# A change to a kernel

A Trainium2 kernel in Tile. Each change is traced through the code before it is run; then its result is given, and at the end why.

## The inputs

From the reference program:

~~~python
D_MODEL = 1024
BATCH = 1
SEQ = 1024
DEPTH = 2
N_MIXERS = 2
CONV_WIDTH = 31
HGRN_HEADS = 8
HGRN_DK = D_MODEL // HGRN_HEADS
HGRN_DV = D_MODEL // HGRN_HEADS
FORGET_DIM = HGRN_HEADS * HGRN_DK
CHUNK = 64
D_FF = 4 * D_MODEL
N_CONV_LAYERS = (DEPTH + 1) // 2
N_HGRN_LAYERS = DEPTH // 2
EPS = 1e-6
kernel_name = "hybrid_conformer_hgrn2_adaln_encoder"
_drawn_inputs = setup_inputs
def setup_inputs(seed: int = 0) -> dict:
    key = jax.random.key(seed)
    ks = jax.random.split(key, 20)
    f32 = jnp.float32
    D = D_MODEL
    def nrm(k, shape, scale):
        return jax.random.normal(k, shape, f32) * scale
    return {
        "x": nrm(ks[0], (BATCH, SEQ, D), 1.0),
        "c": nrm(ks[1], (BATCH, D), 1.0),
        "norm1_g": 1.0 + nrm(ks[2], (DEPTH, D), 0.05),
        "norm2_g": 1.0 + nrm(ks[3], (DEPTH, D), 0.05),
        "ada_w": nrm(ks[4], (DEPTH, D, 6 * D), 0.5 * D ** -0.5),
        "ada_b": nrm(ks[5], (DEPTH, 6 * D), 0.01),
        "mlp_w1": nrm(ks[6], (DEPTH, D, D_FF), D ** -0.5),
        "mlp_w2": nrm(ks[7], (DEPTH, D_FF, D), D_FF ** -0.5),
        "conv_w_in": nrm(ks[8], (N_CONV_LAYERS, D, 2 * D), D ** -0.5),
        "conv_dw_w": nrm(ks[9], (N_CONV_LAYERS, CONV_WIDTH, D), CONV_WIDTH ** -0.5),
        "conv_dw_b": nrm(ks[10], (N_CONV_LAYERS, D), 0.01),
        "conv_ln_g": 1.0 + nrm(ks[11], (N_CONV_LAYERS, D), 0.05),
        "conv_ln_b": nrm(ks[12], (N_CONV_LAYERS, D), 0.01),
        "conv_w_out": nrm(ks[13], (N_CONV_LAYERS, D, D), D ** -0.5),
        "hgrn_w_in": nrm(ks[14], (N_HGRN_LAYERS, D, 5 * D), D ** -0.5),
        "hgrn_lb_logits": nrm(ks[15], (DEPTH, FORGET_DIM), 0.5),
        "hgrn_gn_g": 1.0 + nrm(ks[16], (N_HGRN_LAYERS, D), 0.05),
        "hgrn_w_out": nrm(ks[17], (N_HGRN_LAYERS, D, D), D ** -0.5),
        "final_g": 1.0 + nrm(ks[18], (D,), 0.05),
    }
def setup_inputs(seed=0):
    import zlib
    import numpy as np
    out = dict(_drawn_inputs(seed))
    spreads = {}
    factors = {'norm1_g': 3.638,
     'conv_dw_b': 8.0,
     'conv_ln_g': 4.896,
     'conv_ln_b': 8.0,
     'hgrn_lb_logits': 6.935,
     'hgrn_gn_g': 6.413}
    for name, (base, spread) in spreads.items():
        noise = np.random.default_rng([zlib.crc32(name.encode()), seed]).standard_normal(out[name].shape)
        drawn = base * np.exp(spread * noise) if base else spread * noise
        out[name] = __import__('jax').numpy.asarray(drawn.astype(out[name].dtype))
    for name, factor in factors.items():
        out[name] = (out[name] * factor).astype(out[name].dtype)
    return out
~~~

## The kernel

This version passes the check below. Parts that the changes do not touch are left out, as marked.

~~~python
import itertools
import concourse.bass as bass
import numpy as np
from concourse import mybir
F32 = mybir.dt.float32
F32R = mybir.dt.float32r
U8 = mybir.dt.uint8
I32 = mybir.dt.int32
AF = mybir.ActivationFunctionType
ALU = mybir.AluOpType
P = 128
D = 1024
T = 1024
NB = D // P
H = 512
# ... lines 16 to 22 left out
LEVELS = [1, 2, 4, 8, 16, 32, 64]
GATES = [[], [0], [], [1], [], [2], [], [3], [4, 5, 6, 7]]
QUOTA = [5] + [17] * 7 + [5, 10, 10, 10, 10, 10, 13]
NORM = 3
VSPLIT = 72
AT = [(1, 0, 8), (2, 0, 5), (2, 0, 6)]
DN = 202
DV = 172
NWIN = 3
G = 256
NG = D // G
PASS = [range(0, 5), range(5, 8)]
KEPT = [3, 4]
# ... lines 36 to 49 stand in the diff
SN = [(2, 1), (2, 2), (2, 4)]
SQ = [(1, 1), (1, 2), (1, 4)]
KEEP = 3
QT = 256
AW = 8
PW = [("co", 3), ("co", 4)]
_VECS = [("c", 8), ("norm1_g", 16), ("norm2_g", 16), ("conv_dw_b", 8), ("conv_ln_g", 8), ("conv_ln_b", 8),
         ("hgrn_lb_logits", 16), ("hgrn_gn_g", 8), ("final_g", 8)]
VOFF = {}
_o = 0
# ... lines 60 to 63 left out
class K:
    def __init__(self, tc, ins, out):
        self.tc, self.nc, self.ins, self.out = tc, tc.nc, ins, out
        self.uid = self.ndg = 0
        self.pin = self.pins = False
        self.turn = {"acc": 0, "aux": 0}
        self.pq = self.kept = None
    def nm(self, s):
        self.uid += 1
        return f"{s}_{self.uid}"
    def t512(self, s="t"):
        return self.tp.tile([P, H], F32, tag="t", name=self.nm(s))
    def bank(self, tag):
        self.turn[tag] = (self.turn[tag] + 1) % 4
        pool = self.pq if self.pq is not None and self.turn[tag] == 3 else self.pp
        return pool.tile([P, H], F32, tag=tag, name=self.nm(tag))
    def acc(self):
        return self.bank("acc")
    def aux(self):
        return self.bank("aux")
    def plan(self):
# ... lines 85 to 89 left out
        def out(key, w):
            for b in range(NB):
                L.append(((key, b), [col(w, b)], "std" if b >= NB - KEEP else "spill"))
            for b in range(NB - KEEP - 1, -1, -1):
                L.append(((key, b, "again"), [], "again"))
        w_in = w_in.rearrange("(k p) (h n) -> p k h n", p=P, h=2)
        for ps in range(len(PASS)):
            for g in range(NG):
                for k in range(0, NB, 2):
                    L.append((("ci", ps, g, k // 2), [w_in[:, k + i, :, g * G:(g + 1) * G] for i in range(2)], "whole"))
        out("co", i["conv_w_out"][0])
        for l in range(2):
            if l == 1:
                hw = i["hgrn_w_in"][0]
                for h in range(NH + 1):
                    for part in (1, 2, 0):
                        if h < NH:
                            L.append((("hi", h, part), [col(hw, part * NB + h)], "std"))
                    for k in range(2 if h < NH and h % 2 == 0 else 0):
                        c = 3 * D + h * P
                        L.append((("hv", h, k), [rows(hw[k * H:(k + 1) * H, c:c + 2 * P])], "std"))
                    for g in GATES[h]:
                        L.append((("hi", g, 4), [col(hw, 4 * NB + g)], "std"))
                out("ho", i["hgrn_w_out"][0])
            w1 = i["mlp_w1"][l]
            for p in range(NPAIR):
                c = slice(2 * p * P, (2 * p + 2) * P)
                L.append((("w1", l, p), [rows(w1[k * KH * P:(k + 1) * KH * P, c]) for k in range(2)], "pair"))
        self.wlist = L
        self.windex = {e[0]: j for j, e in enumerate(L)}
# ... lines 120 to 125 stand in the diff
        return self.wp.tile([P, 1024], F32, tag="raw", name=self.nm("raw"), bufs=4)
    def fetch(self, upto):
        while self.fnext <= min(upto, len(self.wlist) - 1):
            key, aps, kind = self.wlist[self.fnext]
            self.raws[key] = []
            if kind == "whole":
                raw = self.raw()
                for i, ap in enumerate(aps):
                    self.nc.sync.dma_start(out=raw[:, self.hs(i)].rearrange("p (h n) -> p h n", h=2), in_=ap)
                self.raws[key].append(raw)
                self.fnext += 1
                continue
            for ap in aps:
                raw = self.raw()
                self.nc.sync.dma_start(out=raw.rearrange("p (k n) -> p k n", n=ap.shape[-1]), in_=ap)
                self.raws[key].append(raw)
# ... lines 142 to 149 stand in the diff
                                "pair": self.prep_pair}[kind](key, aps, raws, kind)
            self.wnext += 1
    def wtiles(self, key):
        pool, tag = self.extra.get(key, ("wp", "w"))
        bufs = {} if key in self.extra else {"bufs": 6}
        return [getattr(self, pool).tile([P, 1024], F32R, tag=tag, name=self.nm(t), **bufs) for t in ("wh", "wl")]
    def prep_std(self, key, aps, raws, kind):
        nc = self.nc
        raw = raws[0]
        n = aps[0].shape[-1]
        wh, wl = self.wtiles(key)
        nc.scalar.copy(out=wh, in_=raw)
        eng = nc.gpsimd if key in PW else nc.vector
        eng.tensor_tensor(out=wl, in0=raw, in1=wh.bitcast(F32), op=ALU.subtract)
        if kind == "whole":
            return wh, wl
        if kind == "spill":
            self.wdram[key] = [self.dp.tile([P, 1024], F32, tag=t, name=t) for t in (self.nm("wd"), self.nm("wd"))]
            for d, w in zip(self.wdram[key], (wh, wl)):
                nc.sync.dma_start(out=d, in_=w.bitcast(F32))
        return [(wh[:, k * n:(k + 1) * n], wl[:, k * n:(k + 1) * n]) for k in range(1024 // n)]
    def prep_again(self, key, aps, raws, kind):
        w = self.wtiles(key)
# ... lines 173 to 204 stand in the diff
        return self.wready[key]
    def mm3(self, ps, w, cols, acts, among=None):
        n = len(acts)
        for k in range(n):
            hi, lo = acts[k][:, 0], acts[k][:, 1]
            wh, wl = (t[:, cols] for t in w[k])
            if among and k in among:
                among[k]()
            m = self.nc.tensor.matmul(ps, wh, hi, start=(k == 0), stop=False)
            if among and k in among:
                self.tc.keep_in_program_order(m)
            self.nc.tensor.matmul(ps, wh, lo, start=False, stop=False)
            self.nc.tensor.matmul(ps, wl, hi, start=False, stop=(k == n - 1))
    def mm3_paced(self, ps, w, acts, swap=False):
        n = len(acts)
        for k in range(n):
            hi, lo = acts[k] if swap else (acts[k][:, 0], acts[k][:, 1])
            wh, wl = w[k]
            for i, (a, b) in enumerate(((wh, hi), (wh, lo), (wl, hi))):
                m = self.nc.tensor.matmul(ps, a, b, start=(k == 0 and i == 0), stop=(k == n - 1 and i == 2))
                if self.pin or self.pins and k + i == 0:
                    self.tc.keep_in_program_order(m)
                    self.pin = False
                yield
    def split(self, dst, src, eng=None):
        self.nc.scalar.copy(out=dst[:, 0], in_=src)
        return (eng or self.nc.vector).tensor_tensor(out=dst[:, 1], in0=src, in1=dst[:, 0].bitcast(F32),
                                                     op=ALU.subtract)
    def setup(self):
# ... lines 234 to 247 left out
        self.AB = cp.tile([P, 2, 2, NB], F32, name="AB")
        self.cond = cp.tile([P, NB], F32, name="cond")
# ... lines 250 to 252 left out
    def V(self, name, layer=0):
        o = VOFF[name] + layer * NB
        return self.vec[:, o:o + NB]
    def setup_late(self):
        nc, sp = self.nc, self.sp
# ... lines 258 to 262 left out
        raw = None
        for i in range(n + 2):
            if i % 4 == 0:
                raw = self.raw()
                w = min(4, n + 2 - i) * G
                nc.sync.dma_start(out=raw[:, 0:w], in_=self.ins["dft"][:, i * G:i * G + w])
            src = raw[:, i % 4 * G:i % 4 * G + (G if i < n else DV)]
            hi, lo = (self.F[i][:, e].rearrange("p c f -> p (c f)") if i < n else self.Gm[:, e, i - n] for e in range(2))
            nc.scalar.copy(out=hi, in_=src)
            nc.vector.tensor_tensor(out=lo, in0=src, in1=hi.bitcast(F32), op=ALU.subtract)
        self.W = sp.tile([P, 2, D], F32, name="W")
# ... lines 274 to 281 left out
    def load_masks(self):
        nc = self.nc
        self.masks = self.sp.tile([P, len(LEVELS), P], U8, name="masks", bufs=1)
        st = self.raw()[:, 0:len(LEVELS) * P]
        nc.sync.dma_start(out=st, in_=self.ins["masks"])
        nc.scalar.copy(out=self.masks.rearrange("p l t -> p (l t)"), in_=st)
    def lower_bounds(self):
# ... lines 289 to 293 left out
        nc.vector.tensor_tensor(out=w[:, 0], in0=l0, in1=w[:, 2], op=ALU.subtract)
        nc.vector.tensor_tensor(out=w[:, 1], in0=l1, in1=w[:, 2], op=ALU.subtract)
        nc.scalar.activation(out=e, in_=e, func=AF.Exp)
        nc.vector.tensor_tensor(out=w[:, 2], in0=w[:, 0], in1=w[:, 1], op=ALU.add)
        nc.vector.reciprocal(out=w[:, 2], in_=w[:, 2])
        nc.vector.tensor_tensor(out=w[:, 0], in0=w[:, 0], in1=w[:, 2], op=ALU.mult)
        nc.vector.tensor_tensor(out=w[:, 1], in0=w[:, 1], in1=w[:, 2], op=ALU.mult)
        nc.vector.tensor_tensor(out=w[:, 1], in0=w[:, 0], in1=w[:, 1], op=ALU.add)
        nc.vector.tensor_tensor(out=w[:, 3], in0=w[:, 1], in1=w[:, 0], op=ALU.subtract)
        nc.vector.tensor_scalar(out=w[:, 4], in0=w[:, 3], scalar1=-1.0, scalar2=1.0, op0=ALU.mult, op1=ALU.add)
        self.lb, self.lbc = w[:, 3], w[:, 4]
    def ada_tile(self, bufs):
        if bufs == "raw":
            return self.raw()
        if bufs:
            return self.sp.tile([P, D], F32, tag="aw", name=self.nm("aw"), bufs=bufs)
        return self.hp.tile([P, D], F32, tag="h", name=self.nm("aw"))
    def cond_rows(self, bufs):
        nc = self.nc
        out = self.sp.tile([P, D], F32, tag="cond", name=self.nm("cond"), bufs=1) if bufs else self.ada_tile(bufs)
        if self.kept is not None:
            nc.sync.dma_start(out=out, in_=self.kept.broadcast_to([P, D]))
            return out
        self.kept = self.dp.tile([1, D], F32, name="kept")
        for s in range(2):
            c, v = (self.t512(t)[0:1] for t in ("c", "silu"))
            nc.sync.dma_start(out=c, in_=self.ins["c"][:, self.hs(s)])
            nc.scalar.activation(out=v, in_=c, func=AF.Sigmoid)
            nc.vector.tensor_tensor(out=v, in0=c, in1=v, op=ALU.mult)
            ps = self.acc()
            nc.tensor.matmul(ps, self.ones_m[0:1], v, start=True, stop=True)
# ... lines 325 to 336 stand in the diff
                                                   accum_out=m)
                if layer == 0 and part == 1:
                    self.tc.keep_in_program_order(i)
            else:
                nc.gpsimd.tensor_tensor(out=raw, in0=raw, in1=cond, op=ALU.mult)
                if late:
                    yield
                i = nc.scalar.activation(out=raw, in_=raw, func=AF.Copy, accum_out=m)
                if late:
                    self.tc.keep_in_program_order(i)
            if eng == "vector" or layer == part // 2 == 0:
                self.ada_done(layer, part, m, b, 1)
            elif b == NB - 1:
                self.ada_done(layer, part, self.mod[:, layer, part], 0, NB, nc.gpsimd)
            if not late:
                yield
    def ada_pe(self, layer, part):
        nc = self.nc
        ps = [self.acc() for _ in range(2)]
        for k in range(NB):
            raw = self.ada_tile(0)
            nc.sync.dma_start(out=raw, in_=self.ins["ada_w"][k * P:(k + 1) * P, :])
            for j in range(2):
                m = nc.tensor.matmul(ps[j][0:1], self.cond[:, k:k + 1], raw[:, self.hs(j)],
                                     start=(k == 0), stop=(k == NB - 1))
                self.tc.keep_in_program_order(m)
        rows = []
        for j in range(2):
            row = self.t512("row")[0:1]
            nc.scalar.copy(out=row, in_=ps[j][0:1])
# ... lines 367 to 371 left out
    def ada_done(self, layer, part, src, b, n, eng=None):
# ... lines 373 to 375 left out
        eng = eng or nc.vector
        eng.tensor_tensor(out=m, in0=src, in1=self.adab[:, o:o + n], op=ALU.add)
        if part in (1, 4):
# ... lines 379 to 385 left out
    def adas(self, items, bufs):
        cond = self.cond_rows(bufs)
        for layer, part in items:
# ... lines 389 to 397 left out
        for _ in range(3):
# ... lines 399 to 401 left out
    def newton(self, ps, n=4):
# ... lines 403 to 407 left out
    def spread(self, r, bank=None, pin=False):
# ... lines 409 to 419 left out
    def token_sums(self, ps, sq, pin=False):
# ... lines 421 to 425 left out
    def sumsq(self, srcs, npool=0, late=False):
# ... lines 427 to 429 left out
        for i in sorted(range(len(srcs)), key=lambda i: (i % n, i)):
# ... lines 431 to 435 left out
            eng, acc = (nc.vector, a) if i < n else (nc.gpsimd, pa)
# ... lines 437 to 445 left out
    def hs(self, s):
        return s if isinstance(s, slice) else slice(s * H, (s + 1) * H)
    def stages(self, srcs, npool=0, ps=None, bank=None, pool=None):
        st = {}
        acc = None
        n = srcs[0].shape[-1]
        for i, x in enumerate(srcs):
# ... lines 453 to 455 left out
            if i:
                eng = self.nc.gpsimd if i < npool else self.nc.vector
# ... lines 458 to 460 left out
        def sums():
# ... lines 462 to 466 left out
    def norm_among(self, layer, s, B, at):
        sums, spread, st = self.stages(self.xs(s)[::-1] if s else self.xs(s))
# ... lines 469 to 479 left out
    def mod_split(self, layer, n, b, t):
# ... lines 481 to 483 left out
        i = self.nc.vector.scalar_tensor_tensor(out=h[:, 1], in0=t, scalar=shift, in1=h[:, 0].bitcast(F32),
                                                op0=ALU.add, op1=ALU.subtract)
        return h, i
    def norm_mod(self, layer, n, s, r):
        ts, res = [], []
        for b in range(NB + 2):
            if b < NB:
                t, i = self.mod_scale(layer, n, s, b, r)
                ts.append(t)
                if b:
                    self.tc.keep_in_program_order(i)
            if b >= 2:
                h, i = self.mod_split(layer, n, b - 2, ts[b - 2])
                self.tc.keep_in_program_order(i)
                res.append(h)
        return res
    def pieces(self, pool, tag, bufs):
        t = [pool.tile([P, 2, H], F32, tag=tag, name=self.nm("ts"), bufs=bufs) for _ in range(KH // 2)]
        return [t[k // 2][:, k % 2] for k in range(KH)]
    def two(self):
        return self.sp.tile([P, 2, H], F32, tag="c", name=self.nm("c"), bufs=CB)
    def mlp_norm(self, layer, s, r, B):
        nc, sp = self.nc, self.sp
        pin = self.tc.keep_in_program_order
        shift = self.mod[:, layer, 3]
        sh1, sh2 = ([shift[:, j * KH + k:j * KH + k + 1] for k in range(KH)] for j in range(2))
        def scale(j, dst):
            for k in range(KH):
                b = j * KH + k
                i = nc.vector.scalar_tensor_tensor(out=dst[k], in0=self.x[b][:, self.hs(s)],
                                                   scalar=self.AB[:, layer, 1, b:b + 1], in1=r,
                                                   op0=ALU.mult, op1=ALU.mult)
# ... lines 516 to 563 stand in the diff
            if s:
                self.tc.keep_in_program_order(i)
    def start(self):
        nc = self.nc
        cond = self.cond_rows(AW)
        for s in range(2):
            self.load_x(s)
        scale = self.ada(0, 1, cond, lambda: self.ada_tile(AW), "vector")
        ps = self.aux()
        for s in range(2):
            sums, _, _ = self.stages(self.xs(s), ps=ps[:, 4 * s:], pool=self.sp)
            sums()
        r = self.newton(ps, 8)
        rs = [self.spread(r[:, 4 * s:4 * s + 4], pin=True) for s in range(2)]
        for _ in scale:
            pass
        self.ada_pe(0, 0)
        h = [[self.hp.tile([P, 2, H], F32R, tag="h", name=self.nm("h")) for _ in range(NB)] for _ in range(2)]
        def scale(b, s, c):
            t = self.t512("h")[:, c]
            nc.vector.scalar_tensor_tensor(out=t, in0=self.x[b][:, self.hs(s)][:, c], scalar=self.AB[:, 0, 0, b:b + 1],
                                           in1=rs[s][:, c], op0=ALU.mult, op1=ALU.mult)
            return b, s, c, t
        def split(b, s, c, t):
            bias = self.gcol(0, 0, b)
            hi, lo = (h[s][b][:, e, c] for e in range(2))
            nc.scalar.activation(out=hi, in_=t, func=AF.Identity, bias=bias)
            nc.vector.scalar_tensor_tensor(out=lo, in0=t, scalar=bias, in1=hi.bitcast(F32),
                                           op0=ALU.add, op1=ALU.subtract)
        first = (PASS[0].stop - 4) * P
        self.prep(0)
        parts = [(b, s, c) for b in range(NB) for s, c in ((0, slice(0, H)), (1, slice(0, first)))]
# ... lines 596 to 609 left out
    def conv_in(self, ps, g, h, U):
        nc = self.nc
        banks = {t: self.acc() if i < 3 else self.mbank() for i, t in enumerate(PASS[ps])}
        for kp in range(NB // 2):
            wh, wl = self.weights(("ci", ps, g, kp))
            for k in range(2 * kp, 2 * kp + 2):
                a, b = (w[:, self.hs(k % 2)] for w in (wh, wl))
                for t, bank in banks.items():
                    c = slice(t % 4 * P, (t % 4 + 1) * P)
                    hi, lo = (h[t // 4][k][:, e, c] for e in range(2))
# ... lines 620 to 624 left out
        for t, bank in banks.items():
# ... lines 626 to 638 left out
    def forward(self, s, g, U):
        nc = self.nc
        Y = []
        for j in range(NWIN):
            ps = self.aux()
            ts = [(i, 4 * s + t) for i, (w, t) in enumerate(SHIFTS) if w == j and 0 <= 4 * s + t < NB]
            for c in range(2):
                out = ps[:, c * G:(c + 1) * G]
                for n, (i, t) in enumerate(ts):
                    fh, fl = (self.F[i][:, e, c] for e in range(2))
                    hi, lo = (U[g, t][:, e] for e in range(2))
# ... lines 650 to 663 left out
    def backward(self, s, g, Y, ys, sums):
# ... lines 665 to 673 left out
        for b in range(G // P):
            y = self.yp.tile([P, H], F32, tag="y", name=self.nm("y"))
            n = g * G // P + b
            bias = self.V("conv_dw_b")[:, n:n + 1]
            nc.scalar.activation(out=y, in_=banks[b], func=AF.Identity, bias=bias)
            if n == 1:
                sums.append(self.qp.tile([P, H], F32, tag="sq", name=self.nm("ysum")))
# ... lines 681 to 683 left out
    def conv_norm(self, ys, sums, s, z):
# ... lines 685 to 689 left out
        nc.scalar.copy(out=m, in_=mu)
        a = [None, None]
        for b in sorted(range(NB), key=lambda b: (b % len(CPOOL), b in CPOOL)):
            y = ys[b]
            pool = b in CPOOL
            eng = nc.gpsimd if pool else nc.vector
# ... lines 696 to 705 left out
        ps = self.mbank()
# ... lines 707 to 709 left out
        yield
        ts = []
        pin = self.tc.keep_in_program_order if s else lambda i: None
        def scale(b):
            i = nc.vector.scalar_tensor_tensor(out=ys[b], in0=ys[b], scalar=self.V("conv_ln_g")[:, b:b + 1], in1=r,
                                               op0=ALU.mult, op1=ALU.mult)
            if b:
                pin(i)
            t = self.t512("sg")
            nc.scalar.activation(out=t, in_=ys[b], func=AF.Sigmoid, bias=self.V("conv_ln_b")[:, b:b + 1])
            ts.append(t)
        def swish(b):
            pin(nc.vector.scalar_tensor_tensor(out=ts[b], in0=ys[b], scalar=self.V("conv_ln_b")[:, b:b + 1], in1=ts[b],
                                               op0=ALU.add, op1=ALU.mult))
        def split(b):
            z.append(self.hp.tile([P, 2, H], F32R, tag="h", name=self.nm("z")))
            i = self.split(z[b], ts[b], nc.gpsimd if b % 2 else None)
            if not b % 2:
                pin(i)
        for b in range(NB + 2):
            for n, f in enumerate((scale, swish, split)):
                if 0 <= b - n < NB:
                    f(b - n)
            yield
    def conv_layer(self, h):
        nc, tc = self.nc, self.tc
        z = [[], []]
        with tc.tile_pool(name="y", bufs=2 * NB) as self.yp:
            Y, S, U = [[], []], [[], []], {}
            norm = iter(())
            with tc.tile_pool(name="conv", bufs=1) as self.sp:
# ... lines 741 to 754 stand in the diff
                        go()
                        if prev:
                            F = self.forward(*prev, U)
                        go()
                        go()
                        if prev:
                            self.backward(*prev, F, Y[prev[0]], S[prev[0]])
                            if prev == (0, NG - 1):
                                norm = self.conv_norm(Y[0], S[0], 0, z[0])
                        go()
                        prev = (ps, g)
                F = self.forward(*prev, U)
                self.x = [self.xp.tile([P, T], F32, tag="x", name=self.nm("x")) for _ in range(NB)]
                for s in range(2):
                    self.load_x(s)
                for _ in norm:
                    pass
                self.backward(*prev, F, Y[1], S[1])
            with tc.tile_pool(name="convout", bufs=6) as self.sp:
                norm = self.conv_norm(Y[1], S[1], 1, z[1])
                with tc.high_priority():
                    for _ in range(6):
                        next(norm)
                def step():
                    for _ in range(2):
                        with tc.high_priority():
                            next(norm, None)
# ... lines 782 to 788 stand in the diff
            b = NB - 1 - n if s else n
            w = self.weights((key, b, "again") if s and n >= KEEP else (key, b), 0 if s and n < KEEP else 3)
            ps = self.acc()
            self.mm3(ps, w, slice(0, P), z[s], among.get((n,)))
            self.residual(ps, layer, 2, b, s)
            step()
    def hidden(self, layer, B, step=lambda: None, among={}):
        nc = self.nc
        A = {i: [self.dp.tile([P, T], F32, tag=t, name=t) for t in (self.nm("hid") for _ in range(NT))]
             for i in ORDER2}
        st = {}
        def evict(ps):
            e = self.t512("e")
            nc.scalar.copy(out=e, in_=ps)
            return e
        def put(ps, e, c):
            nc.vector.tensor_tensor(out=c, in0=ps, in1=e, op=ALU.add)
            nc.vector.scalar_tensor_tensor(out=c, in0=c, scalar=0.0, in1=c, op0=ALU.max, op1=ALU.mult)
            return c
        def store(p, i, c):
            nc.sync.dma_start(out=A[i][p // 2][:, self.hs(p % 2)], in_=c)
        def sub(a, b, out=None):
# ... lines 811 to 864 stand in the diff
        return A
    def output(self, layer, A, mid, step=lambda n: None):
        nc = self.nc
        w2 = self.ins["mlp_w2"][layer].rearrange("(t e k p) n -> t k p e n", p=P, k=2, e=2)
        seq = [(i, t) for i in ORDER2 for t in range(NT)]
        last = layer == 1
        NL = len(seq) - (NT if last else 0)
        R, R1 = {}, {}
        raws, sums, ops = {}, {}, {}
        a3 = lambda x: x.rearrange("p (e n) -> p e n", e=2)
        def wload(t, o, k, dst, pin=True):
            i = nc.sync.dma_start(out=a3(dst), in_=w2[t, k][:, :, o * H:(o + 1) * H])
            if pin:
                self.tc.keep_in_program_order(i)
            return dst
        def hold():
            return self.hp.tile([P, T], F32, tag="h", name=self.nm("hold"))
        def aload(i, t, early):
            a = self.raw() if early else self.two().rearrange("p e n -> p (e n)")
            nc.sync.dma_start(out=a, in_=A[i][t])
            return a
        def load(i, t, early=False):
            if i == 1:
                R1[t] = wload(t, 0, 0, hold(), t >= READY)
            elif i == 5:
                R[t] = wload(t, 1, 0, hold())
            raw = {5: (1, 1), 3: (0, 1), 7: (1, 0), 2: (0, 1), 4: (1, 1)}.get(i)
            raws[i, t] = aload(i, t, early), raw and wload(t, *raw, self.raw())
        def add(i, t):
            act, raw = raws.pop((i, t))
            out, a, b, op = {1: (R1.get(t), None, None, None), 5: (R.get(t), R.get(t), raw, ALU.add),
                             6: (R.get(t), R.get(t), R1.get(t), ALU.subtract),
                             3: (R.get(t), raw, R.get(t), ALU.subtract),
                             7: (R1.get(t), R1.get(t), raw, ALU.subtract)}.get(i, (raw, None, None, None))
            if op is not None:
                nc.gpsimd.tensor_tensor(out=out, in0=a, in1=b, op=op)
            sums[i, t] = act, out
        def split2(src, pl, tag, bufs):
            hi, lo = (pl.tile([P, T], F32R, tag=tag, name=self.nm("o"), **bufs) for _ in range(2))
# ... lines 904 to 906 left out
        def split(i, t):
            act, w = sums.pop((i, t))
            ops[i, t] = split2(w, self.wp, "w", {"bufs": 6}), split2(act, self.sp, "hx", {"bufs": 12})
        def products(ps, w, act, k, first, stop, n=H):
            (wh, wl), (hi, lo) = w, act
            for j in range(4):
                c = slice(k * H + j * P, k * H + (j + 1) * P)
                m = nc.tensor.matmul(ps[j], wh[:, c], hi, start=first, stop=False, skip_group_check=True)
                if self.pin:
                    self.tc.keep_in_program_order(m)
                    self.pin = False
                nc.tensor.matmul(ps[j], wh[:, c], lo, start=False, stop=False, skip_group_check=True)
                nc.tensor.matmul(ps[j], wl[:, c], hi, start=False, stop=stop, skip_group_check=True)
# ... lines 920 to 960 left out
        i, W, fs = 4, {}, []
        for q in range(2):
            cols = slice(H + q * QT, H + (q + 1) * QT)
            ps = [(self.aux if q else self.acc)()[:, 0:QT] for _ in range(4)]
            for t in range(NT):
# ... lines 966 to 973 left out
                a = self.sp.tile([P, 2, 2, QT], F32R, tag="hx", name=self.nm("o"), bufs=12)
                src = a3(act)[:, :, q * QT:(q + 1) * QT]
# ... lines 976 to 981 left out
    def hgrn_in(self, hd, h, out, among={}):
        nc = self.nc
        sp = self.sp
# ... lines 985 to 995 left out
        F = [sp.tile([P, T], F32, tag="e4", name=self.nm("F"), bufs=3) for _ in range(2)]
        KK = [sp.tile([P, T], F32, tag="k4", name=self.nm("K"), bufs=5) for _ in range(2)]
# ... lines 998 to 1045 left out
    def scan(self, hd, e):
        nc, sp = self.nc, self.sp
        F, KK, QQ, q, ks, V = (e[n] for n in ("F", "KK", "QQ", "q", "ks", "V"))
        V = V[hd % 2]
# ... lines 1050 to 1058 left out
        A, B = KK
        dec = [(F[0], 0), (F[1], 0)]
        for li, c in enumerate(LEVELS):
# ... lines 1062 to 1089 left out
            A = N
# ... lines 1091 to 1106 left out
            else:
                src = lambda j: self.view(dec[0][0], dec[0][1] + j, [[2 * nb, 2], [2, nb]])
# ... lines 1109 to 1216 left out
        for i, _ in enumerate(scan):
# ... lines 1218 to 1220 left out
    def hgrn_layer(self, h):
# ... lines 1222 to 1225 left out
        gen = self.adas([(1, 2), (1, 4), (1, 3), (1, 5)], "raw")
        V, vals = {}, iter(())
        for hd in range(NH + 1):
            e = {}
            if hd < NH:
                self.M.append(self.xp.tile([P, T], F32, tag="x", name=self.nm("m")))
# ... lines 1232 to 1268 left out
    def finish(self, s, r=None, npool=NB):
        nc = self.nc
        if r is None:
            sums, spread, st = self.stages(self.xs(s))
# ... lines 1273 to 1293 left out
                tc.tile_pool(name="hp", bufs=2 * NB) as self.hp, tc.tile_pool(name="wp", bufs=3) as self.wp, \
# ... lines 1295 to 1312 left out
    def rest(self, z):
        tc, nc = self.tc, self.nc
        B = {}
        with tc.tile_pool(name="mlp0", bufs=1) as self.sp:
            self.lower_bounds()
            gen = self.adas([(0, 5)], "raw")
            self.out_proj("co", z, 0, 1, among=self.norm_among(0, 0, B, OA))
            A = self.hidden(0, B, lambda: next(gen, None), self.norm_among(0, 1, B, OB))
            gen = self.adas([(1, 1), (1, 0)], "raw")
# ... lines 1322 to 1335 left out
    def part2(self, h2):
# ... lines 1337 to 1347 left out
        B = {}
        with tc.tile_pool(name="mlp1", bufs=1) as self.sp:
            self.out_proj("ho", z, 1, 0)
            self.out_proj("ho", z, 1, 1, among=self.norm_among(1, 0, B, OA))
            A = self.hidden(1, B, among=self.norm_among(1, 1, B, OB))
# ... lines 1353 to 1368 left out
    on = f <= DN // 2
    def dft(n, ok, scale=1.0):
# ... lines 1371 to 1386 left out
def kernel(**inputs):
# ... lines 1388 to 1392 left out
    aps = {n: nc.dram_tensor(f"in_{n}", a.shape, mybir.dt.from_np(a.dtype), kind="ExternalInput").ap()
# ... lines 1394 to 1399 left out
~~~

## The check

Each version is built for the chip and then run in the instruction-level simulator with its race detector on. The run must end, and the outputs must be finite and agree with the reference within bounds. A version can fail by a data race, a semaphore race, a deadlock, NaN or inf, wrong values, a read of memory that it has not written, or a refusal by the build. The simulator fills memory that was never written with NaN and refuses most reads of bytes that still belong to an earlier tile. Tile gives a tile its slot at its first write; tiles of one tag take their slots in the order in which the code first writes them, while other ready work may be reordered; a deadlock over slots is found when the kernel is built.

## Change 1, to the kernel above

~~~diff
--- before.py
+++ after.py
@@ -36,14 +36,15 @@
 SHIFTS = [(j, t) for j in range(NWIN) for t in range(-1, 5)
           if any(0 <= P * t + p - DV * j + PAD < DV + KW - 1 for p in range(P))]
 CPOOL = (5, 6, 7)
-OA = [(0, 4), (1, 2), (1, 3)]
-OB = [(0, 1, 3), (1, 1, 2), (1, 1, 3)]
+OA = [(0, 4), (2, 0), (2, 1)]
+OB = [(0, 1, 3), (1, 2, 0), (1, 2, 1)]
 NPAIR = FF // P // 2
 KH = NB // 2
 ORDER = [1, 2, 5, 6, 3, 7, 4]
 CB = 3
 READY = 4
 EARLY = 2
+EORDER = [5, 3, 6, 7, 4]
 ORDER2 = [1, 5, 6, 3, 7, 2, 4]
 NT = NPAIR // 2
 OUTS = {1: [(0, 1)], 5: [(1, 0)], 6: [(0, 0)], 3: [(0, 0)], 7: [(1, 0), (1, 1)], 2: [(0, 1)], 4: [(1, 1)]}
@@ -120,6 +121,7 @@
         self.extra = {("co", b): ("sp", "a") for b in (3, 4)}
         self.wnext = self.fnext = 0
         self.raws = {}
+        self.early = []
         self.wready = {}
         self.wdram = {}
     def raw(self):
@@ -142,8 +144,13 @@
             self.fnext += 1
     def prep(self, upto):
         while self.wnext <= min(upto, len(self.wlist) - 1):
+            key, aps, kind = self.wlist[self.wnext]
+            if kind == "pair" and self.early:
+                return
             self.fetch(self.wnext)
-            key, aps, kind = self.wlist[self.wnext]
+            if kind == "pair" and key[2] == 0:
+                self.prep_early(key[1])
+                continue
             raws = self.raws.pop(key)
             self.wready[key] = {"std": self.prep_std, "spill": self.prep_std, "again": self.prep_again,
                                 "whole": self.prep_std,
@@ -173,32 +180,49 @@
         for t, d in zip(w, self.wdram[key[:2]]):
             self.nc.sync.dma_start(out=t.bitcast(F32), in_=d)
         return [tuple(t[:, k * P:(k + 1) * P] for t in w) for k in range(NB)]
-    def prep_pair(self, key, aps, raws, kind):
+    def pair(self, raws):
         nc = self.nc
         r1, r2 = (r.rearrange("p (k n) -> p k n", n=2 * P) for r in raws)
         a11, a21, a12, a22 = (r[:, :, j * P:(j + 1) * P] for r in (r1, r2) for j in range(2))
         s1 = self.t512("s1").rearrange("p (k n) -> p k n", n=P)
         ops = {}
-        def split(i, a):
+        src = {1: a11, 2: a12, 5: s1, 6: a11, 3: a12, 7: a21, 4: a22}
+        sums = [(s1, a21, a22, ALU.add), (a21, a11, a21, ALU.subtract), (a11, s1, a11, ALU.subtract),
+                (a12, a12, a11, ALU.subtract)]
+        need = {1: 0, 2: 0, 5: 2, 6: 3}
+        def run(i):
+            while 4 - len(sums) < need.get(i, 4):
+                out, a, b, op = sums.pop(0)
+                nc.gpsimd.tensor_tensor(out=out, in0=a, in1=b, op=op)
             w = self.wp.tile([P, 2, KH * P], F32R, tag="w", name=self.nm("wp"), bufs=6)
             hi, lo = (w[:, j].rearrange("p (k n) -> p k n", n=P) for j in range(2))
-            nc.scalar.copy(out=hi, in_=a)
-            nc.vector.tensor_tensor(out=lo, in0=a, in1=hi.bitcast(F32), op=ALU.subtract)
+            nc.scalar.copy(out=hi, in_=src[i])
+            nc.vector.tensor_tensor(out=lo, in0=src[i], in1=hi.bitcast(F32), op=ALU.subtract)
             ops[i] = w
-        def add(out, a, b, op=ALU.subtract):
-            nc.gpsimd.tensor_tensor(out=out, in0=a, in1=b, op=op)
-        split(1, a11)
-        split(2, a12)
-        add(s1, a21, a22, ALU.add)
-        add(a21, a11, a21)
-        split(5, s1)
-        add(a11, s1, a11)
-        split(6, a11)
-        add(a12, a12, a11)
-        split(3, a12)
-        split(7, a21)
-        split(4, a22)
+        return ops, run
+    def prep_pair(self, key, aps, raws, kind):
+        ops, run = self.pair(raws)
+        for i in ORDER:
+            run(i)
         return ops
+    def prep_early(self, layer):
+        self.fetch(self.wnext + EARLY - 1)
+        pairs = []
+        for p in range(EARLY):
+            key = ("w1", layer, p)
+            pairs.append(self.pair(self.raws.pop(key)))
+            self.wready[key] = pairs[p][0]
+        self.wnext += EARLY
+        self.early = [(p, i) for p in range(EARLY) for i in ORDER[:2]] + [(p, i) for i in EORDER for p in range(EARLY)]
+        self.pairs = pairs
+        self.prep_next(2 * EARLY)
+    def prep_next(self, n=1):
+        for _ in range(n):
+            if self.early:
+                p, i = self.early.pop(0)
+                self.pairs[p][1](i)
+                if i == EORDER[-1]:
+                    self.pairs[p] = None
     def weights(self, key, ahead=2):
         if ahead:
             self.prep(self.windex[key] + ahead)
@@ -325,12 +349,21 @@
             nc.scalar.copy(out=out[:, self.hs(s)], in_=ps)
         nc.sync.dma_start(out=self.kept, in_=out[0:1])
         return out
-    def ada(self, layer, part, cond, tile, eng="vector", late=False):
-        nc = self.nc
-        for b in range(NB):
+    def ada(self, layer, part, cond, tile, eng="vector", late=False, ahead=0):
+        nc = self.nc
+        def load(b):
             raw = tile()
             o = (layer * 6 + part) * NB + b
             nc.sync.dma_start(out=raw, in_=self.ins["ada_t"][o * P:(o + 1) * P, :])
+            return raw
+        raws = []
+        for b in range(NB):
+            if ahead and b == 0:
+                raws.append(load(0))
+                yield
+            if b + ahead < NB:
+                raws.append(load(b + ahead))
+            raw = raws.pop(0)
             m = self.mod[:, layer, part, b:b + 1]
             if eng == "vector":
                 i = nc.vector.scalar_tensor_tensor(out=raw, in0=raw, scalar=1.0, in1=cond, op0=ALU.mult, op1=ALU.mult,
@@ -516,48 +549,67 @@
                 if b:
                     pin(i)
             return dst
-        def split(src, shifts, pool, tag, bufs=None):
+        def split(src, shifts):
             res = []
-            more = {"bufs": bufs} if bufs else {}
             for k in range(KH):
-                h = pool.tile([P, 2, H], F32R, tag=tag, name=self.nm("h"), **more)
-                hi = h[:, 0].bitcast(F32)
-                if shifts is None:
-                    nc.scalar.copy(out=h[:, 0], in_=src[k])
-                    i = nc.vector.tensor_tensor(out=h[:, 1], in0=src[k], in1=hi, op=ALU.subtract)
-                else:
-                    nc.scalar.activation(out=h[:, 0], in_=src[k], func=AF.Identity, bias=shifts[k])
-                    i = nc.vector.scalar_tensor_tensor(out=h[:, 1], in0=src[k], scalar=shifts[k], in1=hi,
-                                                       op0=ALU.add, op1=ALU.subtract)
-                pin(i)
+                h = self.hp.tile([P, 2, H], F32R, tag="h", name=self.nm("h"))
+                nc.scalar.activation(out=h[:, 0], in_=src[k], func=AF.Identity, bias=shifts[k])
+                pin(nc.vector.scalar_tensor_tensor(out=h[:, 1], in0=src[k], scalar=shifts[k],
+                                                   in1=h[:, 0].bitcast(F32), op0=ALU.add, op1=ALU.subtract))
                 res.append(h)
             return res
         if s == 0:
             t21 = [t[:, j] for t in (self.two() for _ in range(KH // 2)) for j in range(2)]
             self.t11 = scale(0, self.pieces(sp, "hx", 12))
-            B[1] = split(self.t11, sh1, self.hp, "h")
+            B[1] = split(self.t11, sh1)
             self.t21 = scale(1, t21)
-            B[2] = split(self.t21, sh2, self.hp, "h")
+            B[2] = split(self.t21, sh2)
             return
         d = self.rp.tile([P, KH], F32, tag="dsh", name=self.nm("dsh"), bufs=1)
         nc.vector.tensor_tensor(out=d, in0=shift[:, KH:], in1=shift[:, 0:KH], op=ALU.subtract)
         t11, t21 = self.t11, self.t21
-        def sub(out, a, b, eng=nc.vector):
+        t12, t22 = (self.pieces(sp, "hx", 12) for _ in range(2))
+        def scale1(dst, j):
+            def f(k):
+                b = j * KH + k
+                pin(nc.vector.scalar_tensor_tensor(out=dst[k], in0=self.x[b][:, self.hs(s)],
+                                                   scalar=self.AB[:, layer, 1, b:b + 1], in1=r,
+                                                   op0=ALU.mult, op1=ALU.mult))
+            return f
+        def sub(out, a, b):
+            return lambda k: pin(nc.vector.tensor_tensor(out=out[k], in0=a[k], in1=b[k], op=ALU.subtract))
+        dsh = [d[:, k:k + 1] for k in range(KH)]
+        todo = [(5, (scale1(t12, 0), sub(t11, t12, t11)), t11, None, "h"),
+                (3, (scale1(t22, 1),), t22, sh2, "hx"),
+                (6, (sub(t11, t22, t11),), t11, sh2, "h"),
+                (7, (sub(t12, t22, t12),), t12, dsh, "hx"),
+                (4, (sub(t21, t21, t11),), t21, None, "hx")]
+        late = []
+        def low():
+            src, h, sh = late.pop(0)
+            hi = h[:, 0].bitcast(F32)
+            if sh is None:
+                pin(nc.vector.tensor_tensor(out=h[:, 1], in0=src, in1=hi, op=ALU.subtract))
+            else:
+                pin(nc.vector.scalar_tensor_tensor(out=h[:, 1], in0=src, scalar=sh, in1=hi,
+                                                   op0=ALU.add, op1=ALU.subtract))
+        for i, make, src, sh, tag in todo:
+            B[i] = []
             for k in range(KH):
-                i = eng.tensor_tensor(out=out[k], in0=a[k], in1=b[k], op=ALU.subtract)
-                if eng is nc.vector:
-                    pin(i)
-        t12 = scale(0, self.pieces(sp, "hx", 12))
-        sub(t11, t12, t11)
-        B[5] = split(t11, None, self.hp, "h")
-        t22 = scale(1, self.pieces(sp, "hx", 12))
-        sub(t11, t22, t11)
-        B[6] = split(t11, sh2, self.hp, "h")
-        sub(t12, t22, t12, nc.gpsimd)
-        B[3] = split(t22, sh2, sp, "hx", 12)
-        sub(t21, t21, t11, nc.gpsimd)
-        B[7] = split(t12, [d[:, k:k + 1] for k in range(KH)], sp, "hx", 12)
-        B[4] = split(t21, None, sp, "hx", 12)
+                for f in make:
+                    f(k)
+                pool, bufs = (self.hp, {}) if tag == "h" else (sp, {"bufs": 12})
+                h = pool.tile([P, 2, H], F32R, tag=tag, name=self.nm("h"), **bufs)
+                if sh is None:
+                    nc.scalar.copy(out=h[:, 0], in_=src[k])
+                else:
+                    nc.scalar.activation(out=h[:, 0], in_=src[k], func=AF.Identity, bias=sh[k])
+                B[i].append(h)
+                late.append((src[k], h, sh and sh[k]))
+                if len(late) > (1 if i == 5 else 2):
+                    low()
+        while late:
+            low()
     def load_x(self, s):
         for b in range(NB):
             i = self.nc.sync.dma_start(out=self.x[b][:, self.hs(s)], in_=self.ins["x"][b * P:(b + 1) * P, self.hs(s)])
@@ -741,14 +793,14 @@
                 self.setup_late()
                 cond = self.sp.tile([P, D], F32, name="condc")
                 nc.sync.dma_start(out=cond, in_=self.kept.broadcast_to([P, D]))
-                gen = itertools.chain(*(self.ada(0, part, cond, self.raw, "vector") for part in (2, 4, 3)))
+                gen = itertools.chain(*(self.ada(0, part, cond, self.raw, "vector", ahead=1) for part in (2, 4, 3)))
                 prev = None
                 for ps in range(2):
                     for g in range(NG):
                         ci = self.conv_in(ps, g, h, U)
                         def go():
                             next(ci)
-                            for _ in range(1 if ps or g else 0):
+                            for _ in range((0, 2, 2, 2, 1, 0, 0, 0)[ps * NG + g]):
                                 next(gen, None)
                             for _ in range(ps):
                                 next(norm, None)
@@ -782,7 +834,8 @@
                 self.out_proj("co", z, 0, 0, step=step)
                 for _ in norm:
                     pass
-        assert next(gen, None) is None
+        for _ in gen:
+            raise AssertionError
         return z
     def out_proj(self, key, z, layer, s, step=lambda: None, among={}):
         for n in range(NB):
@@ -811,54 +864,77 @@
             out = self.qp.tile([P, H], F32, tag="sq", name=self.nm("t")) if out is None else out
             nc.gpsimd.tensor_tensor(out=out, in0=a, in1=b, op=ALU.subtract)
             return out
-        def product(p, i):
-            W = self.weights(("w1", layer, p), 1 if p < NPAIR - 1 else 0)
-            d = st.setdefault(p, {})
+        def begin(p, i):
+            d = st.setdefault(p, {"done": set()})
+            if p < EARLY:
+                self.prep_next()
+                if (p, i) == (1, EORDER[3]):
+                    self.fetch(self.windex["w1", layer, EARLY])
+                ahead = (p, i) == (0, EORDER[4])
+                d["w", i] = self.weights(("w1", layer, p), EARLY if ahead else 0)[i]
+            else:
+                d["w", i] = self.weights(("w1", layer, p), 1 if p < NPAIR - 1 else 0)[i]
             if i in (1, 5):
                 d["bank", i] = self.acc()
             elif i in (2, 4):
                 d["bank", i] = self.aux()
+        def products(p, i, k):
+            d = st[p]
             ps = d["bank", {6: 1, 7: 1, 3: 5}.get(i, i)]
-            f = among.get((p, i), {})
-            for k in range(KH):
-                wh, wl = (W[i][:, j, k * P:(k + 1) * P] for j in range(2))
+            wh, wl = (d["w", i][:, j, k * P:(k + 1) * P] for j in range(2))
+            hi, lo = B[i][k][:, 0], B[i][k][:, 1]
+            f = among.get((p, i), {}).get(k)
+            if f:
+                f()
                 hi, lo = B[i][k][:, 0], B[i][k][:, 1]
-                if k in f:
-                    f[k]()
-                m = nc.tensor.matmul(ps, wh, hi, start=(k == 0 and i not in (3, 6, 7)), stop=False,
-                                     skip_group_check=True)
-                if k in f:
-                    self.tc.keep_in_program_order(m)
-                nc.tensor.matmul(ps, wh, lo, start=False, stop=False, skip_group_check=True)
-                nc.tensor.matmul(ps, wl, hi, start=False, stop=(k == KH - 1), skip_group_check=True)
+            m = nc.tensor.matmul(ps, wh, hi, start=(k == 0 and i not in (3, 6, 7)), stop=False,
+                                 skip_group_check=True)
+            if f:
+                self.tc.keep_in_program_order(m)
+            nc.tensor.matmul(ps, wh, lo, start=False, stop=False, skip_group_check=True)
+            nc.tensor.matmul(ps, wl, hi, start=False, stop=(k == KH - 1), skip_group_check=True)
+        def end(p, i):
+            d = st[p]
+            done = d["done"]
+            done.add(i)
             if i in (1, 5, 6, 7):
-                d["e", i] = evict(ps)
+                d["e", i] = evict(d["bank", {6: 1, 7: 1}.get(i, i)])
             if i == 2:
                 d["c"] = self.two()
-                d["b12"] = put(ps, d["e", 1], d["c"][:, 0])
-            elif i == 3:
-                d["b11"] = put(ps, d["e", 6], d["c"][:, 1])
+                d["b12"] = put(d["bank", 2], d["e", 1], d["c"][:, 0])
+            elif i in (3, 6) and {3, 6} <= done:
+                d["b11"] = put(d["bank", 5], d["e", 6], d["c"][:, 1])
                 store(p, 1, d["b11"])
                 d["t1"] = sub(d["b12"], d["b11"])
                 store(p, 5, d["t1"])
             elif i == 7:
                 d["c"] = self.two()
-                d["b21"] = put(ps, d["e", 5], d["c"][:, 0])
+                d["b21"] = put(d["bank", 1], d["e", 5], d["c"][:, 0])
                 store(p, 2, d["b21"])
             elif i == 4:
-                b22 = put(ps, d["e", 7], d["c"][:, 1])
+                b22 = put(d["bank", 4], d["e", 7], d["c"][:, 1])
                 store(p, 3, b22)
                 t2 = sub(b22, d["t1"])
                 store(p, 6, t2)
                 store(p, 4, sub(d["b21"], t2))
                 store(p, 7, sub(b22, d["b12"], d["b12"]))
                 step()
+        def product(p, i):
+            begin(p, i)
+            for k in range(KH):
+                products(p, i, k)
+            end(p, i)
         for p in range(EARLY):
             for i in ORDER[:2]:
                 product(p, i)
-        for i in ORDER[2:]:
+        for i in EORDER:
             for p in range(EARLY):
-                product(p, i)
+                begin(p, i)
+            for k in range(KH):
+                for p in range(EARLY):
+                    products(p, i, k)
+            for p in range(EARLY):
+                end(p, i)
         for p in range(EARLY, NPAIR):
             for i in ORDER:
                 product(p, i)
~~~

### Trace

1. Hunks in order.
- `OA`/`OB` move the norm hooks; `EORDER` is new.
- `self.early` is new; `prep` gains a gate on "pair" entries and a `prep_early` branch.
- `prep_pair` becomes `pair` with a lazy `run(i)` (tags "w", "t", four raws). `prep_early` and `prep_next` are new.
- `ada` gets `ahead` (tag "raw").
- `mlp_norm` s=1 becomes a `todo` loop with a delayed `low()` (tags "hx", "h", "c").
- The conv layer gets a step table and a stricter assertion.
- `hidden` is split into `begin`/`products`/`end` and interleaves p=0 and p=1 (acc and aux banks).

2. Lazy sums. `sums` holds s1=a21+a22, a21=a11-a21, a11=s1-a11, a12=a12-a11. `need` is 0, 0, 2, 3 for i=1, 2, 5, 6 and 4 for the rest. Could early order 5, 3, 6 read a wrong operand? `run(5)` makes two sums and reads s1. `run(3)` makes all four and reads the final a12. `run(6)` then reads a11, which the fourth sum does not alter. i=1 and i=2 are read before any sum. The bytes match the removed sequence.

3. Is every `d["w", i]` made before `begin` reads it? `early` is (0,1),(0,2),(1,1),(1,2),(0,5),(1,5),(0,3),(1,3),(0,6),(1,6),(0,7),(1,7),(0,4),(1,4). `prep_early` runs four. begin(0,1) runs (0,5), begin(0,2) runs (1,5), begin(1,1) runs (0,3), begin(1,2) runs (1,3). begin(0,5) and begin(1,5) run the 6s, begin(0,3) and begin(1,3) the 7s, begin(0,6) and begin(1,6) the 4s. The list is empty at begin(0,7), so each key exists with room to spare.

4. Who calls `prep_early`? In `out_proj` s=1 at n=5, key again-2 with ahead 3 reaches pair 0. `wnext` moves to pair 2. At n=7 the target is pair 2, and `if kind == "pair" and self.early: return` stops it. At begin(0,4), `weights(..., EARLY)` reaches pair 2 with `early` empty. begin(2,1) then asks for pair 3 and finds pair 2 ready.

5. Slots of "w", 6. At n=5 the again-2, again-1 and again-0 tiles hold all six. (0,1),(0,2) wait for the n=5 products, (1,1),(1,2) for n=6, (0,5),(1,5) for n=7. (0,3) at begin(1,1) takes the slot of (0,1), whose products precede it; (1,3) takes (0,2), (0,6) takes (1,1), (1,6) takes (1,2). The 7s take the 5s and the 4s take the 3s. Pair 2 at begin(0,4) takes four free slots; its last three wait for (0,4), (1,4) and (2,1), whose matmuls do not depend on those tiles. No cycle.

6. Slots of "raw", 4. Pairs 0 and 1 take all four and keep them until their `run(7)` (a11, a21) or `run(4)` (a12, a22), at begin(1,6) at latest. Does another raw get asked for between? The again tiles use no raw, `step()` for the ada generator is only in `i == 4`, and the fetch for pair 2 is at `(1, EORDER[3])`, which is (1,7). All come after release.

7. `hidden` arithmetic. end(5) evicts bank 5 before products of 3 add to it. `start` excludes 3, 6, 7, so the bits stay set and they accumulate. end(6) evicts bank 1 and, since 3 is done, puts bank 5 + e6 into b11. For p≥2 the order is 6 then 3: end(6) skips, end(3) enters with both done. end(7) evicts bank 1 with P1+P6+P7 and adds e5. Same sums. The interleaved p=0 and p=1 groups lie in separate bank tiles, so one's `start` cannot clear the other's bits.

8. Banks of acc: (0,1),(1,1),(0,5),(1,5) make four, as in the earlier order. Aux: (1,2) is named in `begin` but first written after the spread hook at k=0. A slot comes at first write, so the spread takes its own first. The sums and spread bodies are left out; the number of banks requested is unaltered by the move.

9. Hooks. `OB` (1,2,0) and (1,2,1): the hi/lo read before `f()` is of `B[2]`, made at s=0. `B[5]` is first read after begin(0,5), past (1,2,1). For `OA`, (2,1) puts B[1], B[2] in "h" after the s=0 projection has consumed z[0].

10. `mlp_norm` values. Is t11 overwritten by i=6 before the delayed low half of i=5 is emitted? After i=5 only 5.3 remains in `late`; it is emitted at i=3, k=1. i=6 rewrites t11 afterwards. t22 is never rewritten. i=7 rewrites t12, which no pending low reads. Lows 6.2 and 6.3 are emitted in i=7 from t11, which stays as it is. Sources and shifts equal the old ones, d for 7 included.

11. Slots of "hx", 12. t11 2, t12 2, t22 2, B[3] 4 give 10. B[7][0], B[7][1] give 12. B[7][2] needs t22's first tile: its last reader is the i=7 subtraction for k=1, already emitted. B[7][3] takes t22's second tile after the k=3 subtraction. B[4][0] takes t12's first tile, freed by low 7.1 at i=7, k=3. B[4][1] takes t11's first tile after its k=1 subtraction, B[4][2] takes t12's second after low 7.3 (i=4, k=1), B[4][3] t11's second. Each release precedes its need in the pinned Vector order, so the pins close no loop.

12. "h", 16: B[1], B[2], B[5], B[6] are 16 tiles; the last eight follow z[1]. "c", 3: t21 holds two, c(0) the third. c(1) at end(1,2) needs t21's first tile, read last by low 4.1, emitted at (1,2,1). At i=7 c is asked for by p=1 while three are held; its put waits for end(0,4), whose products and put need nothing from it, and that put is unpinned.

13. "t": the size is left out. Two s1 tiles live at once, each ended by the third sum in `run(p,3)`; that sum waits on no later "t" tile. e6 is shorter lived than before. No visible cycle.

14. `ada` with ahead=1: 9 yields per part, 27 in all. The table gives (2+2+2+1)·4 = 28 `next` calls, four `go()` per g. The 28th exhausts the chain, so `for _ in gen: raise` does not fire. b=7 loads nothing more, since 8 < 8 is false, and pops the last raw. One raw stays held over a yield, leaving three for weights that are consumed at once. With ahead=0, load and pop pair as before.

15. Operand rules: subtractions moved from GpSimd to Vector are SBUF fp32, full partitions; `r` is the only operand possibly in PSUM and stands alone with SBUF x. Tile supplies the waits for the Vector reads of results just written.

16. Weighing: no certain fault found. The riskiest new access is B[7]'s first write into reused "hx" slots, closed by `sub(t12, t22, t12)` being t22's last read; next is the unseen size of "t". Forecast: the version should pass.

Verdict before the run: it passes the check (chance of passing: 85 in 100).

### Result

The version passed the check.

## Why change 1 passed

A near version deadlocked:

~~~text
DeadlockException: Deadlock detected!
Tile raw_615_3610 (needed by I-3611, InstDMACopy from kernel.py::141) is waiting for a slot of tag 'raw' of pool 'wp' (bufs=4); all of that tag's slots are held by raw_603_3536, raw_604_3538, raw_605_3540, raw_606_3542.
Tile cond_1152_6613 (needed by I-6614, InstDMACopy from kernel.py::336) is waiting for a slot of tag 'cond' of pool 'mlp0' (bufs=1); all of that tag's slots are held by cond_753_4130.
If the tiles on a line above must be live at the same time, raise bufs= for their tag or give some of them another tag.
  line 1469, in kernel: with _tile.TileContext(nc, schedule_with_timeline_sim=True) as tc:
~~~

From that version to this one:

~~~diff
--- before.py
+++ after.py
@@ -122,4 +122,5 @@
         self.wnext = self.fnext = 0
         self.raws = {}
+        self.early = []
         self.wready = {}
         self.wdram = {}
@@ -144,6 +145,8 @@
     def prep(self, upto):
         while self.wnext <= min(upto, len(self.wlist) - 1):
+            key, aps, kind = self.wlist[self.wnext]
+            if kind == "pair" and self.early:
+                return
             self.fetch(self.wnext)
-            key, aps, kind = self.wlist[self.wnext]
             if kind == "pair" and key[2] == 0:
                 self.prep_early(key[1])
~~~

The easiest place to break is the end of `out_proj` for s=1. At n=5, `ahead` 3 reaches pair 0. `prep_early` takes pairs 0 and 1, whose two raws each fill tag "raw" (`bufs=4`), and moves `wnext` to pair 2. Only four of fourteen `run` calls are made. The raws stay live until each pair's `run(7)` or `run(4)`, the latter at `begin(0,6)` and `begin(1,6)`.

At n=7 the target is pair 2. Here `if kind == "pair" and self.early: return` stops `prep` before `self.fetch(self.wnext)`. Pair 2 is then requested at `begin(0,4)`, or its raws by the `fetch` at `begin(1,7)`, both after the last `run(4)`.

The near version has no such return. It fetches pair 2 at once and writes its "w" tiles ahead of the ten outstanding ones. Pair 2's tiles need its raws. Those need the slots of pairs 0 and 1, whose last readers come with "w" tiles later in the tag's order. That is the cycle. The message shows `raw_615_3610` waiting on four held raws, likely those of pairs 0 and 1. The `cond_1152_6613` line is likely a consequence, since the earlier `cond` is read by an `ada` that also loads raws.

The deciding rule, first-write order within a tag, is the stated Tile rule; the message names the held slots.

The trace in hindsight. The forecast was right. Step 4 decided it: it placed the request for pair 2 at n=7 and quoted the return that stops it. Step 6 gave the reason, four raws kept until `run(7)` or `run(4)`. The order of fourteen `run` calls, the six "w" slots, the twelve "hx" slots and the 27 yields against 28 `next` calls recount correctly. Step 16 ranked the reuse of "hx" above this gate, where the near version broke. Steps 8, 9 and 13 rested partly on left-out lines: the sums and spread bodies, what each hook runs, and the size of "t". The pass settles for the simulator and builder that these slots and banks suffice; no chip run is shown.

To carry over. When a change spreads a weight's preparation over later calls while its source tiles stay live and fill their tag, check that every look-ahead that can prepare the next weight from that tag is held back until the last deferred reader has been emitted. Count both the source tag's slots and the first-write order of the destination tag.
